# A transformer block with token mixing, memory attention and convolutional feed-forward

A Trainium2 kernel in Tile, and a series of changes to it. Each change is traced through the code, then its result is given.

The fp32 operands of the main products are split on ScalarE and VectorE into a high and a low F32R part, and `mm3` multiplies them on TensorE as three matmuls into PSUM. Large products use seven block products instead of eight, through `Seven` and `pair`, with some blocks kept in SBUF and others stored to DRAM tiles such as `wf`, `bf` and `act`. SBUF is shared out as 16 renewable slots of 2048 columns, whole or in halves, besides `res`, `rawb`, `wb`, `tb` and `misc`. PSUM serves two `big` tiles and four `sm` tiles until the feed-forward pool replaces them. Tile derives the waits from the accesses of each tile, and in some stretches `manual_schedule` holds VectorE and ScalarE to code order.

## The inputs

The reference program's inputs, by name, type and shape:

~~~text
x: float32 [1, 1024, 1024]
mem: float32 [1, 256, 1024]
norm_mix_g: float32 [1, 1024]
w_in: float32 [1, 1024, 1536]
pool_w: float32 [1, 4, 128, 128]
pool_scale: float32 [1, 512]
sgu_g: float32 [1, 512]
sgu_w: float32 [1, 4, 128, 128]
sgu_b: float32 [1, 4, 128]
w_out: float32 [1, 1024, 1024]
norm_xattn_g: float32 [1, 1024]
mem_norm_g: float32 [1, 1024]
wq: float32 [1, 1024, 1024]
wk: float32 [1, 1024, 1024]
wv: float32 [1, 1024, 1024]
wo: float32 [1, 1024, 1024]
norm_ffn_g: float32 [1, 1024]
w_up: float32 [1, 1024, 5632]
conv_w: float32 [1, 3, 5632]
conv_b: float32 [1, 5632]
w_down: float32 [1, 2816, 1024]
final_norm_g: float32 [1024]
~~~

## The kernel

This version passes the check below. Parts that the changes do not touch are left out, as marked.

~~~python
from contextlib import ExitStack
import concourse.bass as bass
import concourse.tile as tile
from concourse import mybir
from concourse.masks import make_identity
from concourse._compat import with_exitstack
F32 = mybir.dt.float32
F32R = mybir.dt.float32r
AF = mybir.ActivationFunctionType
ALU = mybir.AluOpType
AX = mybir.AxisListType
ET = mybir.EngineType
P = 128
D = 1024
S = 1024
M = 256
NT = S // P
KT = D // P
DFF = 2816
NF = DFF // P
EPS = 1e-6
WINDOWS = (2, 4, 8, 16)
NPAR = 8 * 4 + 4 + 4 + 44 * 4
@with_exitstack
def kernel_body(ctx: ExitStack, tc: tile.TileContext, a, out: bass.AP):
    nc = tc.nc
    pool = ctx.enter_context(tc.tile_pool(name="sb", bufs=1))
    ps_attn = ExitStack()
    psum = ps_attn.enter_context(
        tc.tile_pool(name="ps", bufs=2, space=bass.MemoryType.PSUM, reuse_waits="tile")
    )
    dram = ctx.enter_context(tc.tile_pool(name="dram", bufs=1, space=bass.MemoryType.DRAM))
# ... lines 33 to 35 left out
    res = [pool.tile([P, D], F32, name=f"res{i}") for i in range(NT)]
    rawb = [pool.tile([P, 1024], F32, name=f"raw{i}") for i in range(2)]
    wb = [pool.tile([P, 1024], F32R, name=f"wb{i}") for i in range(4)]
    tb = [None] * 4
    def renew(i, dt):
        slot[i] = pool.tile([P, 2048], dt, tag=f"slot{i}", name=f"slot{i}")
    def renew_half(i, h, dt):
        hslot[i, h] = pool.tile([P, 1024], dt, tag=f"h{i}_{h}", name=f"h{i}_{h}")
    def renew_temp(i, dt):
        tb[i] = pool.tile([P, 1024], dt, tag=f"tb{i}", name=f"tb{i}")
    def renew_misc(dt):
        return pool.tile([P, 1024], dt, tag="misc", name="misc")
    def half(i, h):
        if i in slot:
            return slot[i][:, h * 1024 : (h + 1) * 1024]
        return hslot[i, h]
    def quarter(s, k):
        return half(s, k % 4 // 2)[:, k % 2 * 512 : k % 2 * 512 + 512]
# ... lines 54 to 62 left out
    ident = pool.tile([P, P], F32, name="ident")
    ones = pool.tile([P, P], F32, name="ones")
    par = pool.tile([P, NPAR], F32, name="par")
    small = pool.tile([P, 192], F32, name="small")
    keep = pool.tile([P, 32], F32, name="keep")
    mhalf = pool.tile([P, 1], F32, name="mhalf")
    inv = pool.tile([P, 16], F32, name="inv")
    def f32(ap):
        return ap.bitcast(F32)
    def big():
        return psum.tile([P, 1024], F32, tag="big", name="big")
    def sm():
        return psum.tile([P, 512], F32, tag="sm", name="sm", bufs=4)
# ... lines 76 to 80 left out
    def tiny(n=1):
        if nsmall[0] + n > 192:
            nsmall[0] = 0
        i = nsmall[0]
        nsmall[0] += n
        return small[:, i : i + n]
    raws = [list(rawb)]
    nraw = [0]
    def raw():
        r = raws[0][nraw[0] % len(raws[0])]
        nraw[0] += 1
        return r
    nw = [0]
    def wpair():
        i = nw[0] % 2
        nw[0] += 1
        return wb[2 * i], wb[2 * i + 1]
    nt = [0]
    trange = [[0, 1, 2, 3]]
    def temp():
        t = tb[trange[0][nt[0] % len(trange[0])]]
        nt[0] += 1
        return t
    def mm(o, l, r, start, stop, more=False):
        i = nc.tensor.matmul(o, l, r, start=start, stop=stop, skip_group_check=more)
    def mm3(o, lh, ll, rh, rl, start, stop, more=False):
        mm(o, lh, rh, start, False, more)
        mm(o, lh, rl, False, False, more)
        mm(o, ll, rh, False, stop, more)
    def transpose(o, i_):
        i = nc.tensor.transpose(o, i_, ident)
    copied = [None]
    def split(src, hi, lo, scale=None):
        if scale is None:
            copied[0] = nc.scalar.copy(hi, src)
            nc.vector.tensor_tensor(lo, src, f32(hi), ALU.subtract)
        else:
            nc.scalar.activation(hi, src, AF.Copy, scale=scale)
            nc.vector.scalar_tensor_tensor(lo, src, scale, f32(hi), ALU.mult, ALU.subtract)
    def load(dst, src):
        nc.sync.dma_start(dst, src)
    def rstd_row(src, r, junk=None):
        ss, v = tiny(), tiny()
        nc.scalar.activation(temp() if junk is None else junk, src, AF.Square, accum_out=ss)
        nc.vector.tensor_scalar(v, ss, 1.0 / D, EPS, ALU.mult, ALU.add)
        nc.gpsimd.tensor_tensor(r, v, mhalf, ALU.pow)
        return r
    def stream(src_ap, k, parts=1):
        r = raw()
        load(r.rearrange("p (k n) -> p k n", k=k), src_ap)
        hi, lo = wpair()
        with tc.high_priority():
            for q in range(parts):
                c = slice(q * 1024 // parts, (q + 1) * 1024 // parts)
                split(r[:, c], hi[:, c], lo[:, c])
        return (hi.rearrange("p (k n) -> p k n", k=k), lo.rearrange("p (k n) -> p k n", k=k))
# ... lines 137 to 145 left out
    def xT(t, k):
        v = lambda s: quarter(s, k)
        return v(4 * t + k // 4), v(4 * t + 2 + k // 4)
    vw = lambda k: tuple(slot[s + k // 4].rearrange("p (k n) -> p k n", k=4)[:, k % 4] for s in (8, 10))
    raws[0] = [half(s, h) for s in (12, 13, 14, 15) for h in (0, 1)] + list(rawb)
    def xload(t, kp):
        r = raw().rearrange("p (k n) -> p k n", k=2)
        load(r, a["xT"][t, kp])
        return r
    def xsplit(t, kp, r):
        for j in range(2):
            k = 2 * kp + j
            hi, lo = xT(t, k)
            split(r[:, j], hi, lo, pg1[:, k : k + 1])
    rx, rv = [], []
    for kp in range(4):
        r, q = (raw().rearrange("p (k n) -> p k n", k=2) for _ in range(2))
        for j in (0, 1) if kp < 2 else (slice(0, 2),):
            load(r[:, j], a["xT"][0, kp][:, j])
            if kp == 0 and j == 0:
                load(par[:, 0:24], a["params"][:, 0:24])
            load(q[:, j], a["w_v"][kp][:, j])
        rx.append(r)
        rv.append(q)
    load(par[:, 24:NPAR], a["params"][:, 24:NPAR])
    for i in range(4):
# ... lines 172 to 182 left out
    nraw[0] = 0
    vps = [sm() for _ in range(4)]
    for k in range(KT):
        wh, wl = vw(k)
# ... lines 187 to 195 left out
    def v_norm(i, ps):
        nc.scalar.activation(vn[i], ps, AF.Gelu, scale=rstd1[i])
        st, mv, vr, rs = tiny(6), tiny(2), tiny(), tiny()
        nc.vector.bn_stats(st, vn[i])
        nc.vector.bn_aggr(mv, st)
        nc.vector.tensor_scalar(vr, mv[:, 1:2], EPS, None, ALU.add)
        nc.gpsimd.tensor_tensor(rs, vr, mhalf, ALU.pow)
        nc.vector.tensor_scalar(vn[i], vn[i], mv[:, 0:1], rs, ALU.subtract, ALU.mult)
    for i in range(4):
        v_norm(i, vps[i])
    sgw = half(14, 0)[:, 0:512].rearrange("p (h t) -> p h t", h=4)
    sgb = half(14, 0)[:, 512:1024]
    load(sgw, a["sgu_w"])
    load(sgb, a["sgu_b"].broadcast_to([P, 512]))
# ... lines 210 to 212 left out
    for i in range(4, 8, 2):
        b = big()
        for j in range(2):
            c = slice((i + j - 4) * P, (i + j - 3) * P)
# ... lines 217 to 221 left out
    wf = [[[dram.tile([P, 1024], F32, tag=f"wf{k}_{cc}_{x}", name=f"wf{k}_{cc}_{x}") for x in range(2)]
           for cc in range(2)] for k in range(7)]
    nform = [0]
    def form_load(cc):
        for j in range(2):
            for n in range(2):
                load(res[2 * j + n].rearrange("p (k n) -> p k n", k=2), a["w_out"][n, 2 + cc if j == 0 else cc])
    def make_form(f, s, hi, lo):
        f11, f12, f21, f22 = f
# ... lines 231 to 241 left out
    def form(cc, s):
        o = 4 + 2 * (nform[0] % 2)
        nform[0] += 1
        hi, lo = (res[o + x].bitcast(F32R) for x in range(2))
        return wf[make_form(res[:4], s, hi, lo)][cc], hi, lo
    def form_store(place, hi, lo):
        nc.sync.dma_start(place[0], f32(hi))
        nc.sync.dma_start(place[1], f32(lo))
    pu_raw = []
    def pu_load(m):
        if m < 8:
            r = raw()
            load(r.rearrange("p (k n) -> p k n", k=8), a["w_pu"][m])
            pu_raw.append(r)
    def in_proj(m):
        pu_load(m + 1)
# ... lines 258 to 263 left out
        wh, wl = (x.rearrange("p (k n) -> p k n", k=8) for x in (hi, lo))
        b = big()
        for t in range(2):
            for k in range(KT):
# ... lines 268 to 275 left out
    def form_steps(n):
        for _ in range(n):
            if len(made) == 2 or (made and not plan):
                form_store(*made.pop(0))
            if plan:
                if plan[0][1] == 0:
                    form_load(plan[0][0])
                made.append(form(*plan.pop(0)))
    plw = misc.rearrange("p (s g d) -> p s g d", s=2, g=4)
    pl = half(15, 0)[:, :512]
    load(pl, a["pool_w"])
    split(pl, misc[:, :512], misc[:, 512:])
    pu_load(0)
    trange[0] = [1, 2, 3]
    for h in range(4):
        b = in_proj(h)
        if h == 0:
            R, dg = tb[0], temp()
            for q in range(2):
                rp = sm()
                for j in range(4):
                    i = 4 * q + j
                    d = dg[:, i * P : (i + 1) * P]
                    nc.vector.tensor_scalar(d, ident, rstd1[i], None, ALU.mult)
                    mm(rp[:, j * P : (j + 1) * P], ones, d, True, True)
                nc.vector.tensor_copy(R[:, q * 512 : (q + 1) * 512], rp)
# ... lines 302 to 305 left out
        for q in range(2):
            zp = sm()
            for j in range(4):
                c = 4 * q + j
# ... lines 310 to 324 left out
    def window(g, b):
# ... lines 326 to 328 left out
        src, w, n = p, 1, 0
        bufs = [half(12, g % 2), half(13, g % 2)]
        while w < win:
            dst = bufs[n % 2]
# ... lines 333 to 340 left out
    def pool_out(g):
        b = big()
        for t in range(2):
            c = slice(t * 512, (t + 1) * 512)
            mm3(b[:, c], plw[:, 0, g], plw[:, 1, g], tb[2][:, c], tb[3][:, c], True, True)
        nc.scalar.activation(Ay(1, g // 2)[:, g % 2], b, AF.Copy, scale=pps[:, g : g + 1])
    renew_temp(2, F32R)
    renew_temp(3, F32R)
    pending = None
    for g in (3, 2, 1):
        b = in_proj(4 + (3 - g))
        if pending is not None:
            pool_out(pending)
        window(g, b)
        pending = g
    b = in_proj(7)
    def add_res(i, n, ps):
        r = res[i][:, n * 512 : (n + 1) * 512]
        nc.vector.tensor_tensor(r, r, ps, ALU.add)
    four = lambda x: x.rearrange("p (c n) -> p c n", c=2)
    halves = lambda i: [half(i, h) for h in range(2)]
    class Seven:
        outs = ([(0, 0)], [(1, 1)], [(1, 0)], [(1, 0)], [(1, 1)], [(0, 0)], [(0, 1)])
        def __init__(self, part, forms, order, a_set, b_set, last=(5, 6)):
            self.part, self.forms, self.a_set, self.b_set = part, forms, a_set, b_set
            self.steps = [(k, cc) for k in (0, 1, 2, 3, 4, *last) for cc in order]
            self.in_val = (1, 3, 5) if last[0] == 5 else (1, 3)
            self.ops = {}
            self.bank = self.val = None
        def operands(self, d):
            if d >= 14:
                return
            k, cc = self.steps[d]
            B = self.b_set(d)
            for x in range(2):
                load(f32(B[x]), self.forms[k][cc][x])
            A = self.a_set(d)
            j, t = ((0, 0), (0, 1), (0, 1), (1, 1), (0, 0), (1, 0), (0, 1))[k]
            split(self.part(j, t, cc), four(A[0]), four(A[1]))
            self.ops[d] = [four(x) for x in (*A, *B)]
        def sums(self, d):
            if d >= 14:
                return
            k, cc = self.steps[d]
            a11, a21, a12, a22 = (self.part(j, t, cc) for j, t in ((0, 0), (0, 1), (1, 0), (1, 1)))
            if k == 1:
                nc.vector.tensor_tensor(a21, a21, a11, ALU.subtract)
            elif k == 2:
                nc.vector.tensor_tensor(a21, a21, a22, ALU.add)
            elif k == 4:
                nc.vector.tensor_tensor(a11, a11, a21, ALU.add)
            elif k == 6:
                nc.vector.tensor_tensor(a21, a12, a21, ALU.subtract)
        def evict(self, k, i):
            for t, n in self.outs[k]:
                add_res(4 * t + i, n, (self.val if k in self.in_val else self.bank)[i])
        def multiply(self, d, rows=range(4)):
            k, cc = self.steps[d]
            ah, al, bh, bl = self.ops[d]
            fresh = k in (0, 1, 5)
            for i in rows:
                cols = slice(i * P, (i + 1) * P)
                o = (self.val if k in self.in_val else self.bank)[i]
                for c in range(2):
                    first, last = d % 2 == 0 and c == 0, d % 2 == 1 and c == 1
                    mm3(o, ah[:, c, cols], al[:, c, cols], bh[:, c], bl[:, c], fresh and first, last, not fresh)
        def evict_step(self, d):
            if d >= 2:
                for i in (0, 1) if d % 2 == 0 else (2, 3):
                    self.evict(self.steps[d][0] - 1, i)
    def wide():
        v = [big(), big()]
        return [v[i // 2][:, i % 2 * 512 : i % 2 * 512 + 512] for i in range(4)]
    in_order = ExitStack()
    in_order.enter_context(tc.manual_schedule(engines={ET.DVE, ET.Activation}))
    mix = Seven(
        lambda j, t, cc: Ay(j, cc)[:, :, t * 512 : (t + 1) * 512],
        wf,
        (1, 0),
        lambda d: wb[:2] if d == 0 else halves((2, 3, 5)[(d - 1) % 3]),
        lambda d: halves((14, 15, 6)[d % 3]),
    )
    mix.bank = [sm() for _ in range(4)]
    mix.operands(0)
    for i in range(8):
# ... lines 426 to 433 left out
    def mem_split(q, r):
        for j in range(4):
            k = 4 * q + j
            split(r[:, j], memT[0][:, k], memT[1][:, k], pgm[:, k : k + 1])
    mem_diag = []
    def mem_row():
        b = big()
        for q in range(2):
            mm(b[:, q * P : (q + 1) * P], ones, mem_diag[q], True, True)
        nc.vector.tensor_copy(Rm, b[:, :256])
    rstd2 = {}
    def token_rstd(i):
        rstd2[i] = rstd_row(res[i], keep[:, 16 + i : 17 + i])
    mem_raw = []
    mem_first = []
    for d in range(14):
        if d == 2:
# ... lines 451 to 461 left out
        if d == 5:
            nc.vector.tensor_scalar(pg2s, pg2, 1.0 / 16, None, ALU.mult)
            for q in range(2):
                mem_raw.append(raw().rearrange("p (k m) -> p k m", k=4))
                load(mem_raw[q], a["memT"][:, 4 * q : 4 * q + 4])
        if d in (7, 8):
            mem_split(d - 7, mem_raw[d - 7])
            mem_raw.append(raw())
            load(mem_raw[-1], a["mem"][d - 7])
        if d in (9, 10):
# ... lines 472 to 475 left out
            nw[0] = 0
            trange[0] = [0, 1]
        if d in (11, 12):
            mem_first.append(stream(a["wk"][d - 11], 8))
        if d == 11:
            for q in range(2):
                mem_diag.append(misc[:, 256 + q * P : 256 + (q + 1) * P])
                nc.vector.tensor_scalar(mem_diag[q], ident, keep[:, 8 + q : 9 + q], None, ALU.mult)
        if d in (12, 13):
            for i in (4, 5) if d == 12 else (6, 7):
                token_rstd(i)
    mem_row()
    for i in range(4):
        mix.evict(6, i)
    for i in range(4):
        token_rstd(i)
    in_order.close()
    for i in range(8, 12):
        renew(i, F32R)
    for i in (12, 13):
        for h in range(2):
            renew_half(i, h, F32R)
    def mem_proj(w, dst):
        for q in range(4):
            b = sm()
            for j in range(2):
                wh, wl = mem_first.pop(0) if mem_first else stream(w[2 * q + j], 8)
                for k in range(KT):
                    mm3(b[:, j * M : (j + 1) * M], wh[:, k], wl[:, k], memT[0][:, k], memT[1][:, k], k == 0, k == KT - 1)
            t = temp()[:, :512]
            nc.vector.tensor_tensor(
                t.rearrange("p (j m) -> p j m", j=2),
                b.rearrange("p (j m) -> p j m", j=2),
                Rm.rearrange("p (o m) -> p o m", o=1).broadcast_to([P, 2, M]),
                ALU.mult,
            )
            t = t.rearrange("p (j m) -> p j m", j=2)
            split(t, dst[0][:, 2 * q : 2 * q + 2], dst[1][:, 2 * q : 2 * q + 2])
    mem_proj(a["wk"], kT)
    mem_proj(a["wv"], vT)
    bf = [[dram.tile([P, 1024], F32, tag=f"bf{j}_{n}", name=f"bf{j}_{n}") for n in range(2)] for j in range(2)]
    wfa = [[[dram.tile([P, 1024], F32, tag=f"wfa{k}_{cc}_{x}", name=f"wfa{k}_{cc}_{x}") for x in range(2)]
            for cc in range(2)] for k in range(7)]
    renew(6, F32)
    for h in range(2):
        renew_half(7, h, F32)
    heads = [(n, h) for h in (1, 3, 0, 2) for n in range(2)]
    wo_raw = []
    def wo_load():
        if len(wo_raw) < len(heads):
            n, h = heads[len(wo_raw)]
            wo_raw.append(raw())
            load(wo_raw[-1].rearrange("p (k n) -> p k n", k=2), a["wo"][n, h])
    for _ in range(3):
        wo_load()
    def B_head(i):
        wo_load()
        n, h = heads[i]
        hi, lo = wpair()
        with tc.high_priority():
            split(wo_raw[i], hi, lo)
        wh, wl = (w.rearrange("p (k n) -> p k n", k=2) for w in (hi, lo))
        f = half(6 + h // 2, n)
        for mt in range(2):
            b = sm()
            c = slice(mt * P, (mt + 1) * P)
            for j in range(2):
                mm3(b, vT[0][:, 2 * h + j, c], vT[1][:, 2 * h + j, c], wh[:, j], wl[:, j], j == 0, j == 1)
            nc.scalar.copy(f[:, mt * 512 : (mt + 1) * 512], b)
        if h % 2:
            nc.sync.dma_start(bf[h // 2][n], f)
    for i in range(8):
        B_head(i)
    plan_a = [(cc, s) for cc in (0, 1) for s in range(7)]
    def form_a(cc, s):
        quarters = [half(6 + j, n) for j in range(2) for n in range(2)]
        if (cc, s) == (1, 0):
            for q in range(4):
                load(quarters[q], bf[q // 2][q % 2])
        hi, lo = halves(4 + nform[0] % 2)
        nform[0] += 1
        return wfa[make_form(quarters, s, hi, lo)][cc], hi, lo
    def form_steps_a(n):
        for _ in range(n):
            if len(made) == 2 or (made and not plan_a):
                form_store(*made.pop(0))
            if plan_a:
                made.append(form_a(*plan_a.pop(0)))
    def turn(src, hi, lo):
        for q in range(2):
            b = sm()
            for j in range(4):
                k = 4 * q + j
                transpose(b[:, j * P : (j + 1) * P], src[:, k * P : (k + 1) * P])
            b = b.rearrange("p (k t) -> p k t", k=4)
            split(b, hi[:, 4 * q : 4 * q + 4], lo[:, 4 * q : 4 * q + 4])
    x2 = {}
    def x2_turn(i):
        t = temp()
        nc.vector.tensor_scalar(t, res[i], rstd2[i], None, ALU.mult)
        hi, lo = wpair()
        x2[i] = tuple(w.rearrange("p (k t) -> p k t", k=8) for w in (hi, lo))
        turn(t, *x2[i])
    def streams_done():
        x2_turn(0)
        raws[0] = list(rawb)
        nraw[0] = 0
        trange[0] = [0, 1, 2, 3]
    Aw = lambda dt: (half(8 + dt // 2, dt % 2), half(12 + dt // 2, dt % 2))
    for dt in range(KT):
        if dt == KT - 1:
            streams_done()
        wh, wl = stream(a["wqT"][dt], 8, 2)
        if dt % 2:
            bs = [sm(), sm()]
        else:
            b = big()
            bs = [b[:, :512], b[:, 512:]]
        for h in range(4):
# ... lines 595 to 598 left out
        if dt % 2:
            for q in range(2):
                split(bs[q], *(x[:, q * 512 : (q + 1) * 512] for x in Aw(dt)), pg2s[:, dt : dt + 1])
        else:
            split(b, *Aw(dt), pg2s[:, dt : dt + 1])
    pr = {}
    def scores(i):
        b = big()
        xh, xl = x2.pop(i)
        for n in range(2):
# ... lines 609 to 627 left out
    def p_turn(i):
        src = pr.pop(i)
        for q in range(2):
            b = sm()
            for j in range(4):
                k = 4 * q + j
                transpose(b[:, j * P : (j + 1) * P], src[:, k * P : (k + 1) * P])
            b = b.rearrange("p (k t) -> p k t", k=4)
            for cc in range(2):
                nc.scalar.copy(Pp(q, cc)[:, :, i * P : (i + 1) * P], b[:, 2 * cc : 2 * cc + 2])
# ... lines 638 to 650 left out
    def xb(name, k):
        return tuple(quarter(s, k) for s in blk[name])
# ... lines 653 to 656 left out
    def norm3_a(i):
        t, ss, v, r = temp(), tiny(), tiny(), keep[:, i : i + 1]
        nc.scalar.activation(t, res[i], AF.Square, accum_out=ss)
        xs[i] = t, ss, v, r
    def norm3_b(i):
        t, ss, v, r = xs[i]
        nc.vector.tensor_scalar(v, ss, 1.0 / D, EPS, ALU.mult, ALU.add)
        nc.gpsimd.tensor_tensor(r, v, mhalf, ALU.pow)
    def norm3_c(i):
        t, ss, v, r = xs[i]
        nc.vector.scalar_tensor_tensor(t, res[i], r, g3, ALU.mult, ALU.mult)
    def x3_turn(i):
# ... lines 669 to 671 left out
        for q in range(2):
            b = sm()
            for j in range(4):
                k = 4 * q + j
                transpose(b[:, j * P : (j + 1) * P], src[:, k * P : (k + 1) * P])
            turned.append(b.rearrange("p (k t) -> p k t", k=4))
        for q, b in enumerate(turned):
            split(b, *(slot[s].rearrange("p (k n) -> p k n", k=4)[:, :, c] for s in blk[f"B{q + 1}{i // 4 + 1}"]))
        for q, b in enumerate(turned):
            s = (8 if i > 3 else 6) + q
            if s in slot:
                nc.scalar.copy(slot[s].rearrange("p (k n) -> p k n", k=4)[:, :, c], b)
            else:
                for h in range(2):
                    whole = half(s, h).rearrange("p (k n) -> p k n", k=2)
                    nc.scalar.copy(whole[:, :, c], b[:, 2 * h : 2 * h + 2])
    NC = NF // 2
    ring = [rawb[0][:, :512], rawb[0][:, 512:], rawb[1][:, :512], rawb[1][:, 512:], misc[:, :512]]
    rA11, rA21, rA22, rA12, rS1 = ring
    def hl(t):
        return t[:, :512], t[:, 512:]
    def blk4(ap):
        return ap.rearrange("p (k f) -> p k f", k=4)
    def load_pair(kind, c):
        f0, f1 = (kind * NF + 2 * c + j for j in range(2))
        load(blk4(rA11), a["w_up"][f0, :, 0:4])
        load(blk4(rA21), a["w_up"][f1, :, 0:4])
        load(blk4(rA22), a["w_up"][f1, :, 4:8])
        load(blk4(rA12), a["w_up"][f0, :, 4:8])
    def first_weights(kind):
        parts = wb if kind else halves(14) + halves(15)
        for r, w in zip((rA11, rA12, rA21, rA22), parts):
            split(r, *hl(w))
        return parts
    in_order = ExitStack()
    in_order.enter_context(tc.manual_schedule(engines={ET.DVE, ET.Activation}))
    A_sets = [None, 12, 8, 9, 12, 8, 9, 12, 8, 9, 12, 6, 0, 12]
    B_sets = [4, 13, 10, 11, 13, 10, 11, 13, 10, 11, 13, 7, 1, 13]
    att = Seven(
        lambda j, t, cc: Pp(j, cc)[:, :, t * 512 : (t + 1) * 512],
        wfa,
        (0, 1),
        lambda d: wb[2:] if d == 0 else halves(A_sets[d]),
        lambda d: halves(4) if d == 0 else halves(B_sets[d]),
        (6, 5),
    )
    att.operands(0)
    att.operands(1)
    att.bank = wide()
    wparts = {}
    for d in range(14):
        if d == 0:
            att.multiply(0)
            p_turn(7)
            att.sums(2)
            att.operands(2)
            att.sums(3)
            continue
        if d == 2:
            att.val = [sm() for _ in range(4)]
        if d == 9:
            renew(6, F32R)
            for h in range(2):
                renew_half(7, h, F32R)
        if d == 10:
            renew(0, F32R)
            renew(1, F32R)
            for i in (8, 9):
                renew(i, F32)
        if d < 10:
            att.operands(d + 2)
            att.sums(d + 3)
            att.multiply(d)
            att.evict_step(d)
        if d == 1:
            load_pair(1, 0)
        if d == 3:
            wparts[1] = first_weights(1)
            load_pair(0, 0)
        if d == 6:
            wparts[0] = first_weights(0)
        if d == 9:
            for i in range(4):
                att.evict(4, i)
                norm3_a(4 + i)
        if d == 10:
            for i in (4, 5):
                norm3_b(i)
                norm3_c(i)
            att.operands(12)
            norm3_b(6)
            norm3_b(7)
            att.multiply(10)
        if d == 11:
            x3_turn(4)
            norm3_c(6)
            att.multiply(11, (0, 1))
            att.evict(6, 0)
            att.evict(6, 1)
            x3_turn(5)
            att.multiply(11, (2, 3))
            att.evict(6, 2)
            att.evict(6, 3)
            att.operands(13)
# ... lines 776 to 781 left out
        if d == 13:
            load_pair(0, 1)
            att.multiply(13)
    for i in range(4):
        att.evict(5, i)
        norm3_a(i)
    for i in range(4):
        renew(i, F32R)
    renew(6, F32)
    for h in range(2):
        renew_half(7, h, F32)
    ps_attn.close()
    psum = ctx.enter_context(
        tc.tile_pool(name="ps2", bufs=4, space=bass.MemoryType.PSUM, reuse_waits="tile")
    )
    bank = [psum.tile([P, 512], F32, tag=f"bank{q}", name=f"bank{q}", bufs=1) for q in range(4)]
    act = [[dram.tile([P, 1024], F32, tag=f"act{c}_{j}", name=f"act{c}_{j}") for j in range(2)] for c in range(NC)]
    def product(o, w, name, start=True, stop=True, more=False):
        wh, wl = (blk4(x) for x in hl(w))
        for k in range(4):
            xh, xl = xb(name, k)
            mm3(o, wh[:, k], wl[:, k], xh, xl, start and k == 0, stop and k == 3, more)
    H = [[tb[0], tb[1]], [tb[2], tb[3]]]
    ntv = [0]
    def conv_sum(kind, c, j):
        h, f = H[kind][j], kind * NF + 2 * c + j
        w = lambda q: pconv[:, f, q : q + 1]
        o = half(15, ntv[0] % 2)
        ntv[0] += 1
        stt = nc.vector.scalar_tensor_tensor
        nc.scalar.activation(o, h, AF.Identity, bias=w(3), scale=w(2))
        stt(o[:, 1:], h[:, : S - 1], w(1), o[:, 1:], ALU.mult, ALU.add)
        stt(o[:, 2:], h[:, : S - 2], w(0), o[:, 2:], ALU.mult, ALU.add)
        return o
    def conv_gate(kind, c, j, o):
        sg = half(7, j)
        if kind == 0:
            nc.scalar.activation(sg, o, AF.Silu)
        else:
            nc.vector.tensor_tensor(sg, sg, o, ALU.mult)
            nc.sync.dma_start(act[c][j], sg)
    def conv(kind, c, j):
        conv_gate(kind, c, j, conv_sum(kind, c, j))
    todo = [(kind, c, q) for c in range(1, NC) for kind in range(2) for q in range(7)]
    ready = {}
    nprep = [0]
    def prepare():
        if nprep[0] >= len(todo):
            return
        kind, c, q = todo[nprep[0]]
        w = wb[nprep[0] % 4]
        ready[kind, c, q] = w
        nprep[0] += 1
        sub = lambda o, x, y: nc.vector.tensor_tensor(o, x, y, ALU.subtract)
        with tc.high_priority():
            if q == 0 and (kind, c) != (0, 1):
                load_pair(kind, c)
            split((rA11, rA12, rA11, rA21, rS1, rA22, rA12)[q], *hl(w))
            if q == 0:
# ... lines 841 to 845 left out
    def pair(kind, c, after=None):
        X, Z, Y, V = val if kind else bank
        (c11, c12), (c21, c22) = (hl(H[kind][j]) for j in range(2))
        add = lambda o, x: nc.vector.tensor_tensor(o, o, x, ALU.add)
        def go(q, o, xname, start=True):
            product(o, ready.pop((kind, c, q)), xname, start, True, not start)
            prepare()
            if after is not None:
                after(q)
        go(0, X, "B11")
        nc.scalar.copy(c11, X)
        go(1, Z, "B21")
        add(c11, Z)
        go(2, X, "T2", False)
        nc.scalar.copy(c21, X)
        go(3, Y, "T3")
        add(c21, Y)
        go(4, X, "T1", False)
        nc.scalar.copy(c22, X)
        add(c22, Y)
        go(5, V, "T4")
        add(c21, V)
        conv(kind, c, 1)
        go(6, X, "B22", False)
        nc.scalar.copy(c12, X)
        conv(kind, c, 0)
    tt = nc.vector.tensor_tensor
    def plain(o, t, wa, wc):
        product(o, wa, f"B1{t + 1}", True, False)
        product(o, wc, f"B2{t + 1}", False)
    w11, w21, w12, w22 = (halves(i) for i in (6, 7, 8, 9))
    def xh(name, h):
        return tuple(half(s, h) for s in blk[name])
    (v11, v12, v21, v22), (g11, g12, g21, g22) = wparts[1], wparts[0]
    both = range(2)
    for h in both:
        tt(w22[h], w22[h], w12[h], ALU.subtract)
    for i in range(4):
        norm3_b(i)
        norm3_c(i)
    plain(bank[0], 1, v11, v12)
    plain(bank[1], 1, v21, v22)
    x3_turn(0)
    x3_turn(1)
    for h in both:
        split(w22[h], *xh("T3", h))
    plain(bank[2], 1, g11, g12)
    x3_turn(2)
    x3_turn(3)
    plain(bank[3], 1, g21, g22)
    for kind in (1, 0):
        for j in both:
            nc.scalar.copy(hl(H[kind][j])[1], bank[2 * (1 - kind) + j])
    val = [sm() for _ in range(4)]
    for h in both:
        tt(w12[h], w12[h], w11[h], ALU.subtract)
        tt(w11[h], w11[h], w22[h], ALU.add)
    renew(9, F32R)
    for h in both:
        split(w12[h], *xh("T1", h))
        tt(w21[h], w21[h], w11[h], ALU.subtract)
    renew(8, F32R)
    for h in both:
        split(w11[h], *xh("T2", h))
    plain(val[0], 0, g11, g12)
    nc.scalar.copy(hl(H[0][0])[0], val[0])
    plain(val[1], 0, g21, g22)
    nc.scalar.copy(hl(H[0][1])[0], val[1])
    for j in both:
        renew_half(15, j, F32)
    sums0 = [conv_sum(0, 0, 0)]
    renew(6, F32R)
    for h in both:
        split(w21[h], *xh("T4", h))
    sums0.append(conv_sum(0, 0, 1))
    plain(val[2], 0, v11, v12)
    prepare()
    prepare()
    plain(val[3], 0, v21, v22)
    prepare()
    for j in both:
        nc.scalar.copy(hl(H[1][j])[0], val[2 + j])
        renew_half(7, j, F32)
    in_order.close()
    for j in both:
        conv_gate(0, 0, j, sums0[j])
    for j in both:
        conv(1, 0, j)
    big_tags = [0, 1, 2, 3, 4, 8, 9, 10, 6, 5, 11]
    small_tags = [(12, 0), (12, 1), (13, 0), (13, 1), (14, 0), (14, 1), (15, 0), (15, 1), (7, 0), (7, 1), None]
    G = [None] * NC
    U = [None] * NC
    def A(c, t, j):
        return act[c][j][:, t * 512 : (t + 1) * 512]
    def B(c, j, n):
        return a["w_down"][2 * c + j, :, n * 512 : (n + 1) * 512]
    def load_first(c):
        renew(big_tags[c], F32)
        G[c] = slot[big_tags[c]].rearrange("p (q n) -> p q n", q=4)
        load(G[c][:, 0], A(c, 0, 0))
        load(G[c][:, 1], B(c, 0, 0))
    def load_second(c):
        if small_tags[c] is None:
            u = renew_misc(F32)
        else:
            renew_half(*small_tags[c], F32)
            u = hslot[small_tags[c]]
        U[c] = u.rearrange("p (q n) -> p q n", q=2)
        load(U[c][:, 0], A(c, 1, 0))
        load(U[c][:, 1], B(c, 0, 1))
        load(G[c][:, 3], B(c, 1, 1))
    def load_third(c):
        load(G[c][:, 2], A(c, 1, 1))
# ... lines 959 to 961 left out
    def operands(t, *srcs):
        bufs, i = sets[t]
        if bufs is tb and i not in renewed:
            renewed.add(i)
            renew_temp(i, F32R)
            renew_temp(i + 1, F32R)
        hi, lo = bufs[i], bufs[i + 1]
        if len(srcs) == 1:
            v = lambda x: x.rearrange("p (q n) -> p q n", q=2)
            split(srcs[0], v(hi), v(lo))
        else:
            for q in range(2):
                split(srcs[q], hi[:, q * 512 : (q + 1) * 512], lo[:, q * 512 : (q + 1) * 512])
        return hi, lo
    def multiply(o, w, i, start, stop, more):
        hi, lo = w
        cols = slice(i * P, (i + 1) * P)
        mm3(o, hi[:, cols], lo[:, cols], hi[:, 512:], lo[:, 512:], start, stop, more)
    sub = lambda o, x, y: nc.vector.tensor_tensor(o, x, y, ALU.subtract)
    none = lambda c: None
    def sum7(c):
        sub(U[c], U[c], G[c][:, 0::3])
    def sum6(c):
        tt(U[c][:, 0], G[c][:, 2], U[c][:, 0], ALU.add)
        sub(U[c][:, 1], G[c][:, 1], U[c][:, 1])
        load(G[c][:, 1], B(c, 1, 0))
    def sum4(c):
        sub(G[c][:, 1], G[c][:, 1], U[c][:, 1])
    def sum5(c):
        load(G[c][:, 2], A(c, 0, 1))
        tt(G[c][:, 0], G[c][:, 0], U[c][:, 0], ALU.add)
        sub(G[c][:, 1], G[c][:, 3], U[c][:, 1])
        load(U[c][:, 1], B(c, 1, 0))
    def sum3(c):
        sub(G[c][:, 2], G[c][:, 2], U[c][:, 0])
# ... lines 997 to 1005 left out
    STEPS = 7 * NC
    AHEAD, SUMS = 3, 5
    ops = {}
    later = {t: [] for t in range(STEPS + 1)}
    def at(t, f, *args):
        later[t].append((f, args))
    def prepare_step(t):
        if t < STEPS:
            k, c = divmod(t, NC)
            ops[t] = operands(t, *products[k][1](c))
    def sum_step(t):
        if t < STEPS:
            k, c = divmod(t, NC)
            products[k][0](c)
    def step(t):
        k, c = divmod(t, NC)
        banks, fresh = products[k][2:4]
        w = ops.pop(t)
        for i in range(4):
            multiply(banks[i], w, i, fresh and c == 0, c == NC - 1, not fresh)
        for f, args in later[t]:
            f(*args)
# ... lines 1028 to 1031 left out
    def free(c):
        return slot[big_tags[c]][:, :1024]
    def square(i):
        small_of[i] = tiny(), tiny(), tiny()
        nc.scalar.activation(free(i - 4), res[i], AF.Square, accum_out=small_of[i][0])
    def power(i):
        ss, v, rs = small_of[i]
        nc.vector.tensor_scalar(v, ss, 1.0 / D, EPS, ALU.mult, ALU.add)
        nc.gpsimd.tensor_tensor(rs, v, mhalf, ALU.pow)
    def scaled(i):
        o = free(i - 4)
        nc.vector.scalar_tensor_tensor(o, res[i], small_of[i][2], gF, ALU.mult, ALU.mult)
        nc.sync.dma_start(out[i * P : (i + 1) * P], o)
    def seed(i):
        tt(bank[i], bank[i], res[i][:, 512:], ALU.add)
    def first_half(i):
        c = slice(0, 512)
        ss = tiny()
        early[i] = free(8 + i // 2)[:, i % 2 * 512 : i % 2 * 512 + 512]
        nc.scalar.activation(free(4 + i)[:, c], res[i][:, c], AF.Square, accum_out=ss)
        tt(early[i], res[i][:, c], gF[:, c], ALU.mult)
        sums[i] = tiny()
        nc.vector.tensor_scalar(sums[i], ss, D * EPS, None, ALU.add)
    tail = {}
    def last_square(i):
        v, ss, rs = tail[i] = tiny(), tiny(), tiny()
        nc.scalar.activation(free(4 + i)[:, 512:], bank[i], AF.Square, accum_out=ss)
        nc.vector.tensor_scalar(v, ss, sums[i], 1.0 / D, ALU.add, ALU.mult)
        nc.gpsimd.tensor_tensor(rs, v, mhalf, ALU.pow)
    def last_scale(i):
        o, rs = free(4 + i), tail[i][2]
        c = slice(512, D)
        nc.scalar.activation(o[:, :512], early[i], AF.Copy, scale=rs)
        nc.vector.scalar_tensor_tensor(o[:, c], bank[i], rs, gF[:, c], ALU.mult, ALU.mult)
        for q in (1, 0):
            cq = slice(q * 512, (q + 1) * 512)
            nc.sync.dma_start(out[i * P : (i + 1) * P, cq], o[:, cq])
    at(2, load_first, 10)
    at(2, load_second, 10)
    for c in range(3, 10):
        at(c - 3, load_second, c)
    for c in range(NC):
        at(c + 8, load_third, c)
    at(20, load, gF, a["gF"].broadcast_to([P, D]))
    for k in range(6):
        for i in range(4):
            for t, n in products[k][4]:
                at((k + 1) * NC + i, add_res, 4 * t + i, n, products[k][2][i])
    for i in range(4):
        at(57 + 2 * i, square, 4 + i)
        at(58 + 2 * i, power, 4 + i)
        at(59 + 2 * i, scaled, 4 + i)
        at(59 + i, seed, i)
        at(67 + i, first_half, i)
    for c in range(1, NC):
        pair(0, c)
        if c < NC - 1:
            pair(1, c)
    ctx.enter_context(tc.manual_schedule(engines={ET.DVE, ET.Activation}))
    c10 = NC - 1
    X, Z, Y, V = val
    (c11, c12), (c21, c22) = (hl(H[1][j]) for j in range(2))
    def go(q, o, xname, start=True):
        product(o, ready.pop((1, c10, q)), xname, start, True, not start)
        prepare()
    def add(o, x):
        tt(o, o, x, ALU.add)
    def conv_parts(j):
        h, f = H[1][j], NF + 2 * c10 + j
        w = lambda q: pconv[:, f, q : q + 1]
        o = half(15, j)
        stt = nc.vector.scalar_tensor_tensor
        sg = half(7, j)
        def shift():
            nc.scalar.activation(o, h, AF.Identity, bias=w(3), scale=w(2))
        def taps():
            stt(o[:, 1:], h[:, : S - 1], w(1), o[:, 1:], ALU.mult, ALU.add)
            stt(o[:, 2:], h[:, : S - 2], w(0), o[:, 2:], ALU.mult, ALU.add)
        def gate():
            tt(sg, sg, o, ALU.mult)
            nc.sync.dma_start(act[c10][j], sg)
        return shift, taps, gate
    shift0, taps0, gate0 = conv_parts(0)
# ... lines 1115 to 1168 left out
def _layout(x, mem, norm_mix_g, w_in, pool_w, pool_scale, sgu_g, sgu_w, sgu_b, w_out, norm_xattn_g, mem_norm_g,
# ... lines 1170 to 1175 left out
    w_p = cols(w_in[:, :512])
    conv = np.stack([conv_w[0], conv_w[1], conv_w[2], conv_b], axis=-1)
    g2 = col(norm_xattn_g[0])
    return {
        "params": np.concatenate(
            [col(norm_mix_g[0]), col(mem_norm_g[0]), g2, g2, col(sgu_g[0]), col(pool_scale[0]),
             conv.reshape(44, P, 4).transpose(1, 0, 2).reshape(P, 176)], axis=1),
        "x": x.reshape(8, P, D),
        "xT": x.T.reshape(4, 2, P, 2, 512).transpose(3, 0, 2, 1, 4),
# ... lines 1185 to 1201 left out
def kernel(**inputs):
# ... lines 1203 to 1208 left out
    for name, v in _layout(**inputs).items():
        v = _np.ascontiguousarray(v)
        arrays[f"in_{name}_dram"] = v
        aps[name] = nc.dram_tensor(f"in_{name}_dram", v.shape, mybir.dt.from_np(v.dtype), kind="ExternalInput").ap()
    out = nc.dram_tensor("out_0_dram", (S, D), F32, kind="ExternalOutput").ap()
# ... lines 1214 to 1218 left out
~~~

## The check

Each version is built for the chip and then run in the instruction-level simulator with its race detector on. The run must end, and the outputs must be finite and agree with the reference within bounds. A version can fail by a data race (a PSUM bank conflict among them), a semaphore race, a deadlock, NaN or inf, wrong values, a read of memory that it has not written, or a refusal by the build. The simulator fills memory that was never written with NaN and refuses most reads of bytes that still belong to an earlier tile. Tile gives a tile its slot at its first write; tiles of one tag take their slots in the order in which the code first writes them, while other ready work may be reordered; a deadlock over slots is found when the kernel is built.

## Change 1, to the kernel above

~~~diff
--- before.py
+++ after.py
@@ -521,6 +521,7 @@
         renew_half(7, h, F32)
     heads = [(n, h) for h in (1, 3, 0, 2) for n in range(2)]
     wo_raw = []
+    kept = []
     def wo_load():
         if len(wo_raw) < len(heads):
             n, h = heads[len(wo_raw)]
@@ -542,8 +543,9 @@
             for j in range(2):
                 mm3(b, vT[0][:, 2 * h + j, c], vT[1][:, 2 * h + j, c], wh[:, j], wl[:, j], j == 0, j == 1)
             nc.scalar.copy(f[:, mt * 512 : (mt + 1) * 512], b)
-        if h % 2:
-            nc.sync.dma_start(bf[h // 2][n], f)
+        kept.append((bf[h // 2][n], f) if h % 2 else None)
+        if i >= 2 and kept[i - 2]:
+            nc.sync.dma_start(*kept[i - 2])
     for i in range(8):
         B_head(i)
     plan_a = [(cc, s) for cc in (0, 1) for s in range(7)]
@@ -930,7 +932,11 @@
     for j in both:
         conv_gate(0, 0, j, sums0[j])
     for j in both:
-        conv(1, 0, j)
+        sums0[j] = conv_sum(1, 0, j)
+    def values_out(q):
+        if q == 4:
+            for j in both:
+                conv_gate(1, 0, j, sums0[j])
     big_tags = [0, 1, 2, 3, 4, 8, 9, 10, 6, 5, 11]
     small_tags = [(12, 0), (12, 1), (13, 0), (13, 1), (14, 0), (14, 1), (15, 0), (15, 1), (7, 0), (7, 1), None]
     G = [None] * NC
@@ -1084,7 +1090,7 @@
         at(59 + i, seed, i)
         at(67 + i, first_half, i)
     for c in range(1, NC):
-        pair(0, c)
+        pair(0, c, values_out if c == 1 else None)
         if c < NC - 1:
             pair(1, c)
     ctx.enter_context(tc.manual_schedule(engines={ET.DVE, ET.Activation}))
~~~

The change issues each `bf` store in `B_head` two heads later through `kept`, and moves the `conv_gate(1, 0, j)` calls into `values_out`, run after step 4 of `pair(0, 1)`. Two things are to be checked: whether every odd head's `f` is stored before a later head overwrites that half of slot 6 or 7, and whether `sums0` and `half(7, j)` stay intact until `values_out` reads them.

`heads` runs h = 1, 1, 3, 3, 0, 0, 2, 2. Heads 0 to 3 write `half(6, 0)`, `half(6, 1)`, `half(7, 0)` and `half(7, 1)`, and heads 4 to 7 write the same four again. The stores of heads 0 to 3 are issued in calls 2 to 5; `kept[4]` and `kept[5]` are `None`. Head i + 4 therefore follows the store of head i in the code, and Tile makes its copy wait for the DMA that reads the half. All four `bf` tiles receive their odd head.

`conv_sum(1, 0, j)` runs with `ntv[0]` at 2 and 3, so its sums lie in `half(15, 0)` and `half(15, 1)`, whose earlier sums `conv_gate(0, 0, j, sums0[j])` has read. The next writes of slots 15 and 7 come from `conv(kind, c, 1)`, after `go(5, V, "T4")`; `values_out` acts inside `go(4, X, "T1", False)`. Five `prepare()` calls lie between. The kernel above already holds `half(7, j)` over seven, from `conv(0, c, j)` to `conv(1, c, j)`, and slot 15 over three, a `q == 0` one included. Both gates read intact operands and store `act[0]`.

Verdict: it passes the check.

Result: the version passed the check.

## Change 2, on top of change 1

~~~diff
--- before.py
+++ after.py
@@ -497,7 +497,7 @@
             renew_half(i, h, F32R)
     def mem_proj(w, dst):
         for q in range(4):
-            b = sm()
+            b = big()[:, :512] if mem_first else sm()
             for j in range(2):
                 wh, wl = mem_first.pop(0) if mem_first else stream(w[2 * q + j], 8)
                 for k in range(KT):
@@ -543,9 +543,8 @@
             for j in range(2):
                 mm3(b, vT[0][:, 2 * h + j, c], vT[1][:, 2 * h + j, c], wh[:, j], wl[:, j], j == 0, j == 1)
             nc.scalar.copy(f[:, mt * 512 : (mt + 1) * 512], b)
-        kept.append((bf[h // 2][n], f) if h % 2 else None)
-        if i >= 2 and kept[i - 2]:
-            nc.sync.dma_start(*kept[i - 2])
+        if h % 2:
+            nc.sync.dma_start(bf[h // 2][n], f)
     for i in range(8):
         B_head(i)
     plan_a = [(cc, s) for cc in (0, 1) for s in range(7)]
~~~

The change gives the `mem_proj` pass that consumes `mem_first` a `big()` tile, and stores each odd head's `f` to `bf` inside its own `B_head` call again. Two things are to be checked: whether the `big` tag has a slot for that pass beside the `mem_row` tile, and whether all four `bf` stores read `f` before the even heads overwrite slots 6 and 7.

`psum` gives the `big` tag two slots. `mem_row` writes one with two matmuls and reads it last in `nc.vector.tensor_copy(Rm, b[:, :256])`; its inputs are `ones` and `mem_diag`, none made by `mem_proj`. That copy ends the tile's life, so a slot comes free for `q == 0`, the only pass that finds `mem_first` filled: it pops both entries. The pass uses columns 0 to 511, 2 KiB, one bank, with the 24 matmuls of j = 0 done on columns 0 to 255 before j = 1 starts on the other 256. Its one reader is the `ALU.mult`, after which the slot is free for the `wqT` loop.

The odd heads are calls 0 to 3 and write `half(6, 0)`, `half(6, 1)`, `half(7, 0)` and `half(7, 1)`. Each call issues `nc.sync.dma_start(bf[h // 2][n], f)` after its two copies into `f`. The even heads, calls 4 to 7, overwrite the same halves in the same order, so each store stands four calls ahead of its overwrite. Tile makes those copies wait for the DMA that reads the half. All four `bf` tiles are whole when `form_a` loads them at `(1, 0)`.

Verdict: it passes the check.

Result: the version passed the check.

## Change 3, to the kernel above

This one passes the check and is taken as given; later changes start from it.

~~~diff
--- before.py
+++ after.py
@@ -721,6 +721,7 @@
     wparts = {}
     for d in range(14):
         if d == 0:
+            load_pair(1, 0)
             att.multiply(0)
             p_turn(7)
             att.sums(2)
@@ -743,12 +744,10 @@
             att.sums(d + 3)
             att.multiply(d)
             att.evict_step(d)
-        if d == 1:
-            load_pair(1, 0)
-        if d == 3:
+        if d == 2:
             wparts[1] = first_weights(1)
             load_pair(0, 0)
-        if d == 6:
+        if d == 5:
             wparts[0] = first_weights(0)
         if d == 9:
             for i in range(4):
~~~

## Change 4, on top of change 3

~~~diff
--- before.py
+++ after.py
@@ -902,6 +902,7 @@
     renew(9, F32R)
     for h in both:
         split(w12[h], *xh("T1", h))
+        tt(w11[h], w11[h], w22[h], ALU.add)
         tt(w21[h], w21[h], w11[h], ALU.subtract)
     renew(8, F32R)
     for h in both:
~~~

The change adds a `tt` that adds `w22[h]` to `w11[h]` between the `T1` split and the `w21` subtraction, keeping the earlier such addition. Two things are to be checked: whether the slot 9 tile behind `w22` may still be read after `renew(9)` and the writes that follow it, and whether `w11` holds the intended sum when `w21` and `T2` are formed.

`w22` was bound by `halves(9)` before `renew(9, F32R)`, so it names the old tile of tag `slot9`, and the pool `sb` has `bufs=1`. In the version it starts from, the last reads of `w22` are the T3 split and the addition into `w11`, both ahead of the renewal. The added `tt` reads `w22[0]` and `w22[1]` behind it.

The new tile is first written by `split(w12[h], *xh("T1", h))` at h = 0. `blk` is not printed: if slot 9 is T1's high part, the write is `copied[0] = nc.scalar.copy(hi, src)`; if it is the low part, the write is the split's subtraction, and the circle closes without the copy. Taken as the high part, that copy needs the one slot. The old tile keeps it until the added `tt` has read both halves. The `tt` stands on VectorE behind the split's subtraction, and `manual_schedule` keeps VectorE in code order. The subtraction reads `f32(hi)`, which the copy has yet to write. The copy waits for the slot, the slot for the `tt`, the `tt` for the subtraction and the subtraction for the copy.

The second place is wrong too: `w11` receives `w22` twice, so T2 and `w21` are formed from a wrong sum. The circle is met first, because slots are settled when the kernel is built, before any value exists.

Verdict: it deadlocks.

Result: the version deadlocked.

~~~text
DeadlockException: Deadlock detected!
Tile slot9_4166 (needed by I-4167, InstTensorCopy from kernel.py::115) is waiting for a slot of tag 'slot9' (without tag= or offset=, a tile's tag is its name) of pool 'sb' (bufs=1); all of that tag's slots are held by slot9_3738.
If the tiles on a line above must be live at the same time, raise bufs= for their tag or give some of them another tag.
  line 1214, in kernel: with _tile.TileContext(nc) as tc:
~~~
